# A change to a kernel

A Trainium2 kernel in raw Bass. Each change is traced through the code before it is run; then its result is given, and at the end why.

## The inputs

From the reference program:

~~~python
D_MODEL = 1024
BATCH = 1
SEQ = 1024
DEPTH = 1
SSM_WIDTH = 512
SSM_GROUP = 16
SSM_GROUPS = SSM_WIDTH // SSM_GROUP
SSM_STATE = 64
STEP_MIN = 0.001
STEP_MAX = 0.1
RET_HEADS = 4
RET_DK = 128
RET_DV = 256
RET_QK_WIDTH = RET_HEADS * RET_DK
RET_V_WIDTH = RET_HEADS * RET_DV
RET_CHUNK = 128
ROPE_BASE = 10000.0
D_FF = 4 * D_MODEL
EPS = 1e-6
IN_WIDTH = SSM_WIDTH + 2 * RET_QK_WIDTH + 2 * RET_V_WIDTH + 2 * D_MODEL
IN_SPLITS = (
    SSM_WIDTH,
    SSM_WIDTH + RET_QK_WIDTH,
    SSM_WIDTH + 2 * RET_QK_WIDTH,
    SSM_WIDTH + 2 * RET_QK_WIDTH + RET_V_WIDTH,
    SSM_WIDTH + 2 * RET_QK_WIDTH + 2 * RET_V_WIDTH,
    SSM_WIDTH + 2 * RET_QK_WIDTH + 2 * RET_V_WIDTH + D_MODEL,
)
kernel_name = "hybrid_s5_retention_gated_trunk"
_drawn_inputs = setup_inputs
def setup_inputs(seed: int = 0) -> dict:
    key = jax.random.key(seed)
    ks = jax.random.split(key, 24)
    f32 = jnp.float32
    nrm = lambda k, shape, scale: jax.random.normal(k, shape, f32) * scale
    G, P, C = SSM_GROUPS, SSM_STATE, SSM_GROUP
    x = jax.random.normal(ks[0], (BATCH, SEQ, D_MODEL), f32)
    w_in = nrm(ks[1], (DEPTH, D_MODEL, IN_WIDTH), D_MODEL ** -0.5)
    lam_re = -0.5 + nrm(ks[2], (DEPTH, G, P), 0.01)
    lam_im = math.pi * jnp.broadcast_to(jnp.arange(P, dtype=f32), (DEPTH, G, P)) + nrm(ks[3], (DEPTH, G, P), 0.01)
    b_re = nrm(ks[4], (DEPTH, G, P, C), (2.0 * C) ** -0.5)
    b_im = nrm(ks[5], (DEPTH, G, P, C), (2.0 * C) ** -0.5)
    c_re = nrm(ks[6], (DEPTH, G, C, P), (2.0 * P) ** -0.5)
    c_im = nrm(ks[7], (DEPTH, G, C, P), (2.0 * P) ** -0.5)
    d_skip = nrm(ks[8], (DEPTH, SSM_WIDTH), 1.0)
    log_step = jax.random.uniform(ks[9], (DEPTH, G), f32, math.log(STEP_MIN), math.log(STEP_MAX))
    w_glu = nrm(ks[10], (DEPTH, SSM_WIDTH, SSM_WIDTH), SSM_WIDTH ** -0.5)
    b_glu = nrm(ks[11], (DEPTH, SSM_WIDTH), 0.01)
    w_proj_ssm = nrm(ks[12], (DEPTH, SSM_WIDTH, D_MODEL), SSM_WIDTH ** -0.5)
    w_proj_ret = nrm(ks[13], (DEPTH, RET_V_WIDTH, D_MODEL), RET_V_WIDTH ** -0.5)
    w_out = nrm(ks[14], (DEPTH, D_MODEL, D_MODEL), D_MODEL ** -0.5)
    norm_mix = 1.0 + nrm(ks[15], (DEPTH, D_MODEL), 0.02)
    norm_mlp = 1.0 + nrm(ks[16], (DEPTH, D_MODEL), 0.02)
    w_up = nrm(ks[17], (DEPTH, D_MODEL, D_FF), D_MODEL ** -0.5)
    w_down = nrm(ks[18], (DEPTH, D_FF, D_MODEL), D_FF ** -0.5)
    norm_final = 1.0 + nrm(ks[19], (D_MODEL,), 0.02)
    return {"x": x, "w_in": w_in, "lam_re": lam_re, "lam_im": lam_im,
            "b_re": b_re, "b_im": b_im, "c_re": c_re, "c_im": c_im,
            "d_skip": d_skip, "log_step": log_step, "w_glu": w_glu, "b_glu": b_glu,
            "w_proj_ssm": w_proj_ssm, "w_proj_ret": w_proj_ret, "w_out": w_out,
            "norm_mix": norm_mix, "norm_mlp": norm_mlp, "w_up": w_up, "w_down": w_down,
            "norm_final": norm_final}
def setup_inputs(seed=0):
    import zlib
    import numpy as np
    out = dict(_drawn_inputs(seed))
    spreads = {}
    factors = {'lam_re': 64.0,
     'lam_im': 37.744,
     'b_re': 52.496,
     'b_im': 53.168,
     'c_re': 53.048,
     'c_im': 53.04,
     'log_step': 38.336,
     'b_glu': 45.957,
     'norm_mix': 3.938,
     'norm_mlp': 3.286,
     'norm_final': 8.182}
    for name, (base, spread) in spreads.items():
        noise = np.random.default_rng([zlib.crc32(name.encode()), seed]).standard_normal(out[name].shape)
        drawn = base * np.exp(spread * noise) if base else spread * noise
        out[name] = __import__('jax').numpy.asarray(drawn.astype(out[name].dtype))
    for name, factor in factors.items():
        out[name] = (out[name] * factor).astype(out[name].dtype)
    return out
~~~

## The kernel

This version passes the check below. Parts that the changes do not touch are left out, as marked.

~~~python
from contextlib import ExitStack
import concourse.bass as bass
from concourse import mybir
F32 = mybir.dt.float32
F32R = mybir.dt.float32r
BF16 = mybir.dt.bfloat16
I32 = mybir.dt.int32
ALU = mybir.AluOpType
ACT = mybir.ActivationFunctionType
P = 128
SEQ = 1024
D = 1024
KT = D // P
NCH = SEQ // P
HALF = 512
# ... lines 16 to 25 left out
NT = SEQ // T
# ... lines 27 to 30 left out
HEADS, DK, DV = 4, 128, 256
# ... lines 32 to 38 left out
LD_U, LD_GATE, LD_GLU, LD_PA, LD_RET, LD_PB, LD_OUT, LD_MLP = 0, 4, 20, 22, 26, 50, 58, 66
GR_U, GR_GATE, GR_GLU, GR_PA, GR_RET, GR_PB, GR_OUT, GR_MLP = 0, 1, 5, 6, 8, 16, 18, 20
# ... lines 41 to 65 left out
STEPS_PAIR = 2 * NCH
LD_PAIR, OUT_PAIR = 12, 24
PER_WIN = 11
def pooled(n):
    return n + 1 - 4 * MT
# ... lines 71 to 83 left out
def build(nc, t):
    with ExitStack() as ctx:
# ... lines 86 to 89 left out
        ident = sb("ident", [P, P])
# ... lines 91 to 123 left out
        with ExitStack() as r:
            z_hi = sb("z_hi", [P, KT, SEQ], F32R, r)
            z_lo = sb("z_lo", [P, KT, SEQ], F32R, r)
        with ExitStack() as r:
            h_res = sb("h_res", [P, NCH, D], F32, r)
            hid_hi = sb("hid_hi", [P, FT, SEQ], F32R, r)
            dw_hi = sb("dw_hi", [P, 2, FT, HALF], F32R, r)
            dw_lo = sb("dw_lo", [P, 2, FT, HALF], F32R, r)
            with ExitStack() as q:
                hid_lo = sb("hid_lo", [P, FT, SEQ], F32R, q)
            zb = sb("zb", [P, 2, D], F32, r)
        ctx.enter_context(nc.sbuf_tensor("region1", [P, 2 * KT * SEQ], F32))
# ... lines 136 to 152 left out
        y_raw = sb("y_raw", [P, MT, SEQ], F32, ph)
# ... lines 154 to 170 left out
        with ExitStack() as r:
# ... lines 172 to 183 left out
            with ExitStack() as q:
                y_ch = sb("y_ch", [P, SEQ], F32, q)
            hst = sb("hst", [P, 2, QP, NT + 1], F32, r)
            ta = sb("ta", [P, SEQ], F32, r)
            tb = sb("tb", [P, SEQ], F32, r)
        with ExitStack() as r:
            glu_s = sb("glu_s", [P, MT, HALF], F32, r)
            y_hl = sb("y_hl", [P, MT, 2, SEQ], F32R, r)
# ... lines 192 to 195 left out
        with ExitStack() as r:
# ... lines 197 to 209 left out
            yb = sb("yb", [P, DV], F32, r)
            oss = sb("oss", [P, 2], F32, r)
            ors = sb("ors", [P, 1], F32, r)
            yb_raw = sb("yb_raw", [P, KT, SEQ], F32, r)
        with ExitStack() as r:
            m_hi = sb("m_hi", [P, KT, SEQ], F32R, r)
            m_lo = sb("m_lo", [P, KT, SEQ], F32R, r)
# ... lines 217 to 229 left out
        aux = ctx.enter_context(nc.psum_tensor("aux", [P, 4, HALF], F32))
        u_dram = nc.dram_tensor("u_dram", (MT, P, T, NT), F32, kind="Internal").ap()
        y_dram = nc.dram_tensor("y_dram", (MT, P, T, NT), F32, kind="Internal").ap()
        gate_dram = nc.dram_tensor("gate_dram", (2 * KT, P, SEQ), F32, kind="Internal").ap()
        ma_dram = nc.dram_tensor("ma_dram", (KT, P, SEQ), F32, kind="Internal").ap()
# ... lines 235 to 263 left out
        chain_v = sem("chain_v")
# ... lines 265 to 305 left out
        yb_ready = sem("yb_ready")
        yb_turned = sem("yb_turned")
        yb_stored = sem("yb_stored")
# ... lines 309 to 337 left out
        stored = sem("stored")
# ... lines 339 to 346 left out
        def _(sp):
# ... lines 348 to 373 left out
            halves = [slice(gp * STATE, (gp + 1) * STATE) for gp in range(2)]
# ... lines 375 to 409 left out
            for base, w in ((LD_PB, w_pb), (LD_OUT, w_o)):
# ... lines 411 to 444 left out
            for p, c in enumerate(DOWN_ORDER[:-1]):
                if p == NCH - 2:
                    sp.wait_ge(f_done, 1)
                    sp.dma_start(out_rows[:, DOWN_ORDER[-1], 0:HALF], h_res[:, DOWN_ORDER[-1], 0:HALF])\
                      .then_inc(stored, 16)
                sp.wait_ge(f_scaled, p + 1)
                sp.dma_start(out_rows[:, c, :], h_res[:, c, :]).then_inc(stored, 16)
            sp.wait_ge(stored, 16 * (NCH + 1))
        @block.gpsimd
        def _(pool):
# ... lines 455 to 482 left out
            def regular(n, gr, i, seen, freed):
                split(raw[n % 2], 16 * (seen + 1), n % 2, gr % 2, 2 * i, pooled(n), freed=freed if i == 0 else None)
# ... lines 485 to 517 left out
            for i in range(4):
                n = LD_PB + i
                cast(raw[n % 2], 16 * (g_slot + i // 2 + 1), n % 2, GR_PB % 2, 2 * i, freed=OUT_PB - 8 if i == 0 else None)
            pool.wait_ge(lo_done, SP_YB + KT)
            for base, gr in ((LD_PB, GR_PB), (LD_OUT, GR_OUT)):
                for j in range(1 if base == LD_PB else 0, 2):
                    for i in range(4):
                        n = base + 4 * j + i
                        regular(n, gr + j, i, g_slot + (n - LD_PB) // 2, OUT_PB + 8 * (gr + j - GR_PB) - 8)
            def plain_split(n, dst_hi, dst_lo, done):
                s = n % 2
                pool.wait_ge(raw[s], 16 * (g_slot + (n - LD_PB) // 2 + 1))
# ... lines 530 to 536 left out
            for i in range(2):
                n = LD_MLP + i
                plain_split(n, flat(pw_hi[:, KH * i:KH * i + KH, :]), flat(pw_lo[:, KH * i:KH * i + KH, :]), pooled(n))
            for j in range(2):
                n = LD_MLP + 2 + j
                plain_split(n, flat(dw_hi[:, j, :, :]), flat(dw_lo[:, j, :, :]), pooled(n))
            pc = Chain(pool, pool_step)
            def win_block(g, first):
# ... lines 545 to 547 left out
                seen = g_slot + (LD_MLP - LD_PB) // 2 + 2 * N_PLAIN
# ... lines 549 to 588 left out
        def _(pe):
# ... lines 590 to 626 left out
            def turn_x(c):
# ... lines 628 to 631 left out
                for b in range(2):
# ... lines 633 to 640 left out
                    for q in range(4):
# ... lines 642 to 645 left out
                        else:
                            mm = nc.tensor.transpose(out, x, ident[:])
                    mm.then_inc(z_turned, 1)
            def turn_prm():
# ... lines 650 to 652 left out
                nc.tensor.transpose(aux[:, 3, 0:40], prm[0:40, :], ident[0:40, 0:40])
                nc.tensor.transpose(aux[:, 3, 40:40 + PAIRS], prm[STATE:STATE + PAIRS, :],
                                    ident[STATE:STATE + PAIRS, STATE:STATE + PAIRS]).then_inc(prm_turned, 1)
            def turn_c():
                pe.wait_ge(par_in, 16 * 8)
                for ri in range(2):
                    for m in range(MT):
                        mm = nc.tensor.transpose(aux[:, ri, m * P:(m + 1) * P], c_raw[:, ri, m, :], ident[:])
# ... lines 661 to 666 left out
            nc.tensor.transpose(aux[:, 0, 0:KT], nm_raw[:], ident[0:KT, 0:KT]).then_inc(nm_turned, 1)
# ... lines 668 to 680 left out
            def batch(b, steps):
                def gate(o):
# ... lines 683 to 686 left out
                    cs = slice(d % 2 * P, (d % 2 + 1) * P)
# ... lines 688 to 695 left out
                def turn_ab():
# ... lines 697 to 699 left out
                    for ri, src in enumerate((abr, abi)):
                        for q in range(QP):
                            mm = nc.tensor.transpose(aux[:, ri, q * P:(q + 1) * P],
                                                     src[:, q, :, :].rearrange("p t c -> p (t c)"), ident[:])
                    mm.then_inc(ab_turned, 1)
                def impulse():
                    for g in range(GB):
                        q, gp = g // 2, g % 2
                        rows = slice(gp * STATE, (gp + 1) * STATE)
# ... lines 709 to 725 left out
                def outputs():
# ... lines 727 to 732 left out
                    for q in range(QP):
                        for ri, mat in enumerate((car, can)):
                            for gp in range(2):
                                rows = slice(gp * STATE, (gp + 1) * STATE)
# ... lines 737 to 761 left out
                        if j == 0 and d == 0:
                            pe.wait_ge(lo_done, SP_YA + 4 * (half + 1))
                        features(n, (GR_PA + j) % 2, MT, d * P, y_hi, y_lo, half,
                                 w_wait=LD_PA + 2 * j + 1 if half == 0 and d == 0 else None)
            def g_part(p, c, k):
                n = OUT_RET + OUT_PAIR * p + c
                slot = GR_RET + 3 * p & 1
                if k == 0:
                    pe.wait_ge(out_free, n - 3)
                if c == 0 and k % 2 == 0:
                    pe.wait_ge(w_ready, LD_RET + LD_PAIR * p + k // 2 + 1)
                mm = three(acc[:, n % 4, :], z_hi[:, k, c * P:(c + 1) * P], z_lo[:, k, c * P:(c + 1) * P],
                           w_hi[:, slot, k, :], w_lo[:, slot, k, :], k == 0, k == KT - 1)
                if k == KT - 1:
                    mm.then_inc(out_ready, 1)
            def qkv_part(p, s, k):
                n = OUT_RET + OUT_PAIR * p + NCH + s
                e, c = s // NCH, s % NCH
                slot = GR_RET + 3 * p + 1 + e & 1
                if k == 0:
                    pe.wait_ge(out_free, n - 3)
                if c == 0 and k % 2 == 0:
                    pe.wait_ge(w_ready, LD_RET + LD_PAIR * p + 4 * (e + 1) + k // 2 + 1)
                mm = three(acc[:, n % 4, :], z_hi[:, k, c * P:(c + 1) * P], z_lo[:, k, c * P:(c + 1) * P],
                           w_hi[:, slot, k, :], w_lo[:, slot, k, :], k == 0, k == KT - 1)
                if k == KT - 1:
                    mm.then_inc(out_ready, 1)
            def pb_first(k):
                pe.wait_ge(yb_lo, k + 1)
                pb_outputs(k, (0, 2))
            def pb_second(k):
                pe.wait_ge(lo_done, SP_YB + k + 1)
                pb_outputs(k, (1, 3))
            def pb_outputs(k, outs):
                slot = GR_PB % 2
                if k % 2 == 0:
                    pe.wait_ge(w_ready, LD_PB + k // 2 + 1)
                for o in outs:
                    d, half = o // 2, o % 2
                    if k == 0:
                        wait_bank(OUT_PB + o)
                    mm = three(acc[:, (OUT_PB + o) % 4, :], w_hi[:, slot, k, d * P:(d + 1) * P],
                               w_lo[:, slot, k, d * P:(d + 1) * P], z_hi[:, k, half * HALF:(half + 1) * HALF],
                               z_lo[:, k, half * HALF:(half + 1) * HALF], k == 0, k == KT - 1)
                    if k == KT - 1:
                        mm.then_inc(out_ready, 1)
            def pair(p, more):
                t0 = STEPS_PAIR * p
                def cnt(s):
                    return t0 + s + 1
                def updates(s):
# ... lines 813 to 820 stand in the diff
                    pe.wait_ge(qkt_ready, cnt(s))
                    nc.tensor.matmul(aux[:, 1, 0:P], qkt[:, 1, :], qkt[:, 0, :], start=True, stop=True)\
                      .then_inc(scores, 1)
                    if s % NCH < NCH - 1:
                        if updates(s) >= 1:
                            pe.wait_ge(state_ready, updates(s))
                        nc.tensor.matmul(aux[:, 3, 0:DV], kvk[:, s % 2, :], vv[:, s % 2, :], start=True, stop=True)
                def attend(s):
                    c = s % NCH
                    pe.wait_ge(prob_ready, cnt(s))
                    if t0 + s >= 1:
                        pe.wait_ge(yb_ready, cnt(s - 1))
                    mm = nc.tensor.matmul(aux[:, 2, 0:DV], prob[:], vv[:, s % 2, :], start=True, stop=(c == 0))
                    if c >= 1:
                        pe.wait_ge(state_ready, updates(s))
                        mm = nc.tensor.matmul(aux[:, 2, 0:DV], qkt[:, 0, :], state[:], start=False, stop=True)
# ... lines 837 to 844 stand in the diff
                    for k in range(KT):
                        if tail < 0:
                            qkv_part(p, s, k)
                        elif more:
                            g_part(p + 1, tail, k)
                        elif k in (2, 5, 7) and tail < 2:
                            i = 3 * tail + k // 3
                            if i == 0:
                                pb_first(0)
                            if i < N_EARLY - 1:
                                pb_first(i + 1)
                            if 1 <= i < N_EARLY:
                                pb_second(i - 1)
                            if i == N_EARLY - 1:
                                pb_second(i)
                            if i == N_EARLY:
# ... lines 861 to 870 stand in the diff
                            score(s - 1)
                if more:
                    for c in range(3, NCH):
                        for k in range(KT):
                            g_part(p + 1, c, k)
                else:
                    for k in (6, 7):
                        pe.wait_ge(lo_done, SP_YB + k + 1)
                        pb_outputs(k, range(4))
            for c in range(NCH):
                for k in range(KT):
                    g_part(0, c, k)
            for p in range(N_PAIR):
                pair(p, p < N_PAIR - 1)
            for j in range(2):
                for d in range(4):
                    for half in range(2):
                        n = OUT_PB + 8 * j + 2 * d + half
                        if n < OUT_PB + 4:
                            continue
                        slot = (GR_PB + j) % 2
                        wait_bank(n)
                        for k in range(KT):
                            if d == 0 and half == 0 and k % 2 == 0:
                                pe.wait_ge(w_ready, LD_PB + 4 * j + k // 2 + 1)
                            mm = three(acc[:, n % 4, :], w_hi[:, slot, k, d * P:(d + 1) * P],
                                       w_lo[:, slot, k, d * P:(d + 1) * P], z_hi[:, k, half * HALF:(half + 1) * HALF],
                                       z_lo[:, k, half * HALF:(half + 1) * HALF], k == 0, k == KT - 1)
                        mm.then_inc(out_ready, 1)
            def turn_z2(c):
                pe.wait_ge(z2_scaled, c + 1)
                for b in range(2):
                    n = 2 * c + b
                    if n >= 4:
                        pe.wait_ge(lo_done, SP_Z2 + n - 3)
                    for q in range(4):
                        k = 4 * b + q
                        mm = nc.tensor.transpose(aux[:, n % 4, q * P:(q + 1) * P], zb[:, c % 2, k * P:(k + 1) * P],
                                                 ident[:])
                    mm.then_inc(z2_turned, 1)
            for j in range(2):
                for c in range(NCH):
                    n = OUT_OUT + 8 * j + c
                    slot = (GR_OUT + j) % 2
                    wait_bank(n)
                    for k in range(KT):
                        if n == OUT_OUT:
                            pe.wait_ge(lo_done, SP_M + 2 * k + 2)
                        if c == 0 and k % 2 == 0:
                            pe.wait_ge(w_ready, LD_OUT + 4 * j + k // 2 + 1)
                        mm = three(acc[:, n % 4, :], m_hi[:, k, c * P:(c + 1) * P], m_lo[:, k, c * P:(c + 1) * P],
# ... lines 922 to 969 left out
            def win_block(g, first, last=False):
                a = {"A11": (m_hi[:, 0:KH, 0:HALF], m_lo[:, 0:KH, 0:HALF]),
                     "A12": (m_hi[:, KH:KT, 0:HALF], m_lo[:, KH:KT, 0:HALF]),
                     "A22": (m_hi[:, KH:KT, HALF:SEQ], m_lo[:, KH:KT, HALF:SEQ]),
                     "S1": (m_hi[:, 0:KH, HALF:SEQ], m_lo[:, 0:KH, HALF:SEQ]),
# ... lines 975 to 998 left out
        def _(act):
            def hi_split(dst, src):
                nc.scalar.activation(dst, src, ACT.Copy).then_inc(hi_done, 1)
            act.dma_start(ident[:], t["ident"]).then_inc(ident_in, 16)
# ... lines 1003 to 1016 left out
            def diag_x(c):
# ... lines 1018 to 1021 left out
                nc.scalar.activation(diag[:, c, :], ident[:], ACT.Copy, scale=rs1[:, c:c + 1]).then_inc(diag_ready, 1)
            def weigh_u(i, halves=(0, 1)):
                act.wait_ge(raw[i % 2], 16 * (i // 2 + 1))
                for j in halves:
                    w, k = stage[:, i % 2, j * HALF:(j + 1) * HALF], 2 * i + j
                    ins = nc.scalar.activation(w, w, ACT.Copy, scale=nm[:, k:k + 1])
                if 1 in halves:
                    ins.then_inc(u_weighed, 1)
            def scale_x(c):
                act.wait_ge(x_rooted, c)
                nc.scalar.activation(x_in[:, c, :], x_in[:, c, :], ACT.Copy, scale=rs1[:, c:c + 1]).then_inc(x_scaled, 1)
# ... lines 1033 to 1035 left out
            nc.scalar.activation(nm[:], aux[:, 0, 0:KT], ACT.Copy).then_inc(nm_ready, 1)
# ... lines 1037 to 1049 left out
            nc.scalar.activation(prm[STATE:STATE + PAIRS, :].rearrange("p (e s) -> p e s", e=2),
                                 ls_raw[STATE:STATE + PAIRS, 0:2].unsqueeze(2).broadcast_to([PAIRS, 2, STATE]),
                                 ACT.Copy).then_inc(ls_wide, 1)
# ... lines 1053 to 1060 left out
            nc.scalar.activation(coef[:, 0:2, :], aux[:, 3, 0:2 * PAIRS].rearrange("p (i q) -> p i q", i=2), ACT.Copy)
            nc.scalar.activation(skip_glu[:], aux[:, 3, 2 * PAIRS:40].rearrange("p (i m) -> p i m", i=2), ACT.Copy)
            nc.scalar.activation(coef[:, 2, :], aux[:, 3, 40:40 + PAIRS], ACT.Copy).then_inc(prm_ready, 1)
# ... lines 1064 to 1071 left out
            def gate_round(b, i):
                n = LD_GATE + i
                act.wait_ge(raw[n % 2], b * 32 + 16 * (n // 2 + 1))
                for j in range(4):
                    k = 4 * (i % 2) + j
                    ins = nc.scalar.activation(gate_tile(w_hi, i)[:, j, :], gate_raw(n)[:, j, :], ACT.Copy,
                                               scale=nm[:, k:k + 1])
                ins.then_inc(gate_hi, 1)
            def take_ct():
                act.wait_ge(ct_turned, 1)
                for ri, dst in enumerate((ctr, cti)):
                    for gp in range(2):
                        rows = slice(gp * STATE, (gp + 1) * STATE)
                        src = aux[rows, ri, :].rearrange("p (m q e c) -> p m q e c", q=QP, e=2, c=CH)[:, :, :, gp, :]
                        ins = nc.scalar.activation(dst[rows, :, :].rearrange("p (m q) c -> p m q c", m=MT), src, ACT.Copy)
                        ins.then_inc(ct_ready, 1) if ri == 1 and gp == 1 else None
            for n in range(8):
# ... lines 1089 to 1091 left out
                ch_ins = nc.scalar.activation(u_all[:, m, :, half * w:(half + 1) * w],
                                              acc[:, n % 4, :].rearrange("p (c j) -> p j c", j=T), ACT.Copy)
# ... lines 1094 to 1110 left out
            def batch(b, steps):
# ... lines 1112 to 1120 left out
                def store_y():
                    act.wait_ge(y_prod, b + 1)
                    nc.scalar.activation(y_blk[:].rearrange("p (q e) s -> p e q s", e=2),
                                         aux[:, 2:4, :].rearrange("p e (q s) -> p e q s", q=QP), ACT.Copy)\
# ... lines 1125 to 1129 left out
                for o in range(8):
# ... lines 1131 to 1133 left out
                    if o == steps[0]:
# ... lines 1135 to 1138 left out
                        nc.scalar.activation(abt[:].rearrange("p r q s -> p r (q s)"), aux[:, 0:2, :], ACT.Copy)\
                          .then_inc(ab_ready, 1)
                        nc.scalar.activation(toep[0:CH, :, :].rearrange("p (b g) s -> p b (g s)", b=2),
                                             aux[0:CH, 2:4, :], ACT.Copy).then_inc(kern_ready, 1)
# ... lines 1143 to 1179 left out
                    if half == 1:
                        act.wait_ge(out_free, OUT_GLU + m + 1)
                    nc.scalar.activation(glu_s[:, m, :], acc[:, n % 4, :], ACT.Sigmoid, bias=bglu[:, m:m + 1])\
                      .then_inc(glu_sig, 1)
                act.wait_ge(out_ready, OUT_GLU + MT * (half + 1))
                for m in range(MT):
                    n = half * MT + m
                    act.wait_ge(out_free, OUT_GLU + n + 1)
                    hi_split(y_hi[:, m, half * HALF:(half + 1) * HALF], y_raw[:, m, half * HALF:(half + 1) * HALF])
            act.dma_start(rope[:], t["rope"].rearrange("(c p) f -> p c f", p=P)).then_inc(ret_in, 16)
            act.dma_start(gam[:], t["gam"]).then_inc(ret_in, 16)
            act.dma_start(mask[:], t["mask"]).then_inc(ret_in, 16)
            order = [(j, half, d) for j in range(2) for half in range(2) for d in range(4)]
            def load_ga(n):
                j, half, d = order[n]
                i = (n + MT) % GA
                act.dma_start(ga_t[i], gate_dram[4 * j + d, :, half * HALF:(half + 1) * HALF])\
                   .then_inc(ga_in[i], 16)
            load_ga(0)
            load_ga(1)
            act.wait_ge(out_free, OUT_GLU + 8)
            for n in range(2, GA):
                load_ga(n)
            for n, (j, half, d) in enumerate(order):
                i = (n + MT) % GA
                act.wait_ge(out_free, OUT_PA + n + 1)
                act.dma_start(ma_dram[4 * j + d, :, half * HALF:(half + 1) * HALF], ga_t[i])\
                   .then_inc(ma_sent[i], 16)
                if n >= 2 and n - 2 + GA < len(order):
                    act.wait_ge(ma_sent[(n - 2 + MT) % GA], 16 * ((n - 2) // GA + 1))
                    load_ga(n - 2 + GA)
            act.wait_ge(lo_done, SP_YA + 8)
            act.wait_ge(ret_in, 48)
            def g_sigmoid(p, c):
                n = OUT_RET + OUT_PAIR * p + c
                act.wait_ge(out_ready, n + 1)
                nc.scalar.activation(silu_g[:, c, :], acc[:, n % 4, :], ACT.Sigmoid).then_inc(sig_g, 1)
            def pair(p, more):
                t0 = STEPS_PAIR * p
                def cnt(s):
                    return t0 + s + 1
                def take_qkv(s):
                    h = 2 * p + s // NCH
                    n = OUT_RET + OUT_PAIR * p + NCH + s
                    act.wait_ge(out_ready, n + 1)
                    nc.scalar.activation(qk[:, s % 2, 0, :], acc[:, n % 4, 0:DK], ACT.Copy, scale=gam[:, h:h + 1])
                    nc.scalar.activation(qk[:, s % 2, 1, :], acc[:, n % 4, DK:2 * DK], ACT.Copy,
                                         scale=gam[:, h + HEADS:h + HEADS + 1])
                    nc.scalar.activation(vv[:, s % 2, :], acc[:, n % 4, 2 * DK:], ACT.Copy).then_inc(out_free, 1)
                def take_yb(s):
# ... lines 1230 to 1236 stand in the diff
                    nc.scalar.activation(aux[:, 2, DV:HALF], aux[:, 2, 0:DV], ACT.Square, accum_out=oss[:, s % 2:s % 2 + 1])\
                      .then_inc(o_ss, 1)
                def take_qkt(s):
                    act.wait_ge(qk_turned, cnt(s))
                    nc.scalar.activation(qkt[:].rearrange("p a s -> p (a s)"), aux[:, 0, 0:2 * P], ACT.Copy)\
                      .then_inc(qkt_ready, 1)
                def hi_yb(k, cols=slice(0, SEQ)):
                    dst, src = z_hi[:, k, cols], yb_raw[:, k, cols]
                    if cols.stop == HALF:
                        nc.scalar.activation(dst, src, ACT.Copy).then_inc(yb_hi, 1)
                    elif cols.stop < SEQ:
                        nc.scalar.activation(dst, src, ACT.Copy).then_inc(hi_part, 1)
                    else:
                        hi_split(dst, src)
                act.wait_ge(out_free, OUT_RET + OUT_PAIR * p + NCH)
                for s in range(1, STEPS_PAIR + 4):
                    tail = s - STEPS_PAIR
                    if tail <= 0:
                        take_qkv(s - 1)
# ... lines 1256 to 1269 stand in the diff
                    if more and tail >= 1:
                        g_sigmoid(p + 1, tail - 1)
                    if tail == 0 and not more:
                        for k in range(2, KT - 2):
                            hi_yb(k, slice(HALF if k < N_EARLY else 0, SEQ))
                    elif tail == 1 and not more:
                        act.wait_ge(yb_stored, NCH * HEADS - 1)
                        for k in (KT - 2, KT - 1):
                            hi_yb(k, slice(0, SEQ - P))
                    elif tail == 2 and not more:
                        act.wait_ge(yb_stored, NCH * HEADS)
                        for k in (KT - 2, KT - 1):
                            hi_yb(k, slice(SEQ - P, SEQ))
                if more:
                    for c in range(3, NCH):
                        g_sigmoid(p + 1, c)
            for c in range(NCH):
                g_sigmoid(0, c)
            for i in range(GA):
                act.wait_ge(ma_sent[i], 16 * len([n for n in range(len(order)) if (n + MT) % GA == i]))
            def block_of(n):
                return n // 2, n % 2
            def load_gb(n):
                d, half = block_of(n)
                act.dma_start(gb_t[:, n % 2, :], gate_dram[KT + d, :, half * HALF:(half + 1) * HALF])\
                   .then_inc(gb_in[n % 2], 16)
            def load_ma(n):
                d, half = block_of(n)
                act.dma_start(ma_t[:], ma_dram[d, :, half * HALF:(half + 1) * HALF]).then_inc(ma_in, 16)
            load_gb(0)
            load_gb(1)
            load_ma(0)
            for p in range(N_PAIR):
                pair(p, p < N_PAIR - 1)
            for n in range(16):
                d, half = block_of(n)
                act.wait_ge(merged, n + 1)
                if n + 1 < 16:
                    load_ma(n + 1)
                hi_split(m_hi[:, d, half * HALF:(half + 1) * HALF], gb_t[:, n % 2, :])
                if n + 2 < 16:
                    act.wait_ge(lo_done, SP_M + n + 1)
                    load_gb(n + 2)
            act.wait_ge(out_ready, OUT_OUT)
            act.wait_ge(lo_done, SP_M + 16)
            for c in range(NCH):
                act.dma_start(h_res[:, c, :], x_rows[:, c, :]).then_inc(xr_in[c], 16)
            nmlp_row = t["norm_mlp"]
            act.wait_ge(out_ready, OUT_OUT + 8)
            act.dma_start(nmlp[:], bass.AP(tensor=nmlp_row.tensor, offset=0, ap=[[0, P], [1, D]])).then_inc(nmlp_in, 16)
# ... lines 1320 to 1337 left out
            def s_hi(n, dst, src):
                act.wait_ge(s_raw, n)
                nc.scalar.activation(dst, src, ACT.Copy).then_inc(s_cast, 1)
# ... lines 1341 to 1348 left out
            def second_hi(i, dst):
                act.wait_ge(raw[i % 2], 16 * (LD_RET // 2 + HEADS + (LD_MLP - LD_PB) // 2 + 2 + i // 2 + 1))
                nc.scalar.activation(dst, stage[:, i % 2, :], ACT.Copy).then_inc(second_cast, 1)
# ... lines 1352 to 1363 left out
            for u in range(2):
                nc.scalar.activation(m_hi[:, 2 * u:2 * u + 2, HALF:SEQ], s1_sum[:, 2 * u:2 * u + 2, :], ACT.Copy)\
                  .then_inc(s_cast, 1)
            for u in range(2):
                act.wait_ge(s_done, 5 + u)
                act.wait_ge(s_raw, 7 + u)
                nc.scalar.activation(s4_hi[:, 2 * u:2 * u + 2, :], s4_sum[:, 2 * u:2 * u + 2, :], ACT.Copy)\
                  .then_inc(s_cast, 1)
            def win_block(g, last=False):
# ... lines 1373 to 1375 left out
                nc.scalar.activation(tmp[:, 0, :], aux[:, 0, :], ACT.Copy).then_inc(p1_in, 1)
# ... lines 1377 to 1385 left out
            def dw_hi_part(g, j):
                act.wait_ge(raw[j], g * 32 + 16 * (LD_RET // 2 + HEADS + (LD_MLP - LD_PB) // 2 + 2 * N_PLAIN + 2))
                nc.scalar.activation(dw_hi[:, j, :, :].rearrange("p k c -> p (k c)"), stage[:, j, :], ACT.Copy)\
# ... lines 1389 to 1398 left out
            def scale_f(p):
                act.wait_ge(f_done_pool, p + 1)
                act.wait_ge(f_rstd, p // 2 + 1)
                nc.scalar.activation(h_res[:, DOWN_ORDER[p], :], h_res[:, DOWN_ORDER[p], :], ACT.Copy,
                                     scale=rs2[:, p:p + 1]).then_inc(f_scaled, 1)
            def square_half(j):
                act.wait_ge(out_free, OUT_WIN + 16 * (N_WIN - 1) + 15 + j)
                act.wait_ge(f_ss, NCH - 1)
                hs = slice(j * HALF, (j + 1) * HALF)
# ... lines 1408 to 1425 left out
            act.dma_start(out_rows[:, DOWN_ORDER[-1], HALF:D], h_res[:, DOWN_ORDER[-1], HALF:D]).then_inc(stored, 16)
        @block.vector
        def _(dve):
# ... lines 1429 to 1433 left out
            def weight_lo(n, slot, u0, done):
                dve.wait_ge(hi_pool, done)
                V.tensor_tensor(w_lo[:, slot, u0:u0 + 2, :].rearrange("p k c -> p (k c)"), stage[:, n % 2, :],
                                w_hi[:, slot, u0:u0 + 2, :].rearrange("p k c -> p (k c)").bitcast(F32), ALU.subtract)\
                 .then_inc(w_ready, 1)
# ... lines 1439 to 1650 left out
            def powers(pr, pi, i0, count):
                n = 1
                while n < count:
                    src, dst, top = slice(i0, i0 + n), slice(i0 + n, i0 + 2 * n), slice(i0 + n - 1, i0 + n)
# ... lines 1655 to 1711 left out
            def scan(b):
# ... lines 1713 to 1724 left out
                for ri in range(2):
                    for q in range(QP):
                        seg = slice(q * NT, (q + 1) * NT)
# ... lines 1728 to 1737 left out
            def gelu(b, more):
# ... lines 1739 to 1746 left out
                if more:
# ... lines 1748 to 1757 left out
            def phases():
# ... lines 1759 to 1761 left out
                while n < NT:
                    if n in (8, 64):
                        unit(sr, si)
                    parts_of = 1 if n * 2 * PAIRS <= SEQ else 2
                    step_of = PAIRS // parts_of
                    for p0 in range(0, PAIRS, step_of):
                        ps = slice(p0, p0 + step_of)
# ... lines 1769 to 1804 left out
            for half in range(2):
                hs = slice(half * HALF, (half + 1) * HALF)
# ... lines 1807 to 1815 left out
            def ret_lo(p, e, i):
                n = LD_RET + LD_PAIR * p + 4 * e + i
                weight_lo(n, GR_RET + 3 * p + e & 1, 2 * i, pooled(n))
            for n in range(16):
# ... lines 1820 to 1823 left out
                if n in (9, 10, 12, 13):
                    ret_lo(0, 0, (9, 10, 12, 13).index(n))
# ... lines 1826 to 1829 left out
                V.tensor_tensor(silu_g[:, c, :], acc[:, n % 4, :], silu_g[:, c, :], ALU.mult).then_inc(out_free, 1)
            def pair(p, more):
                t0 = STEPS_PAIR * p
                def cnt(s):
                    return t0 + s + 1
                def rotate(s):
                    dve.wait_ge(out_free, OUT_RET + OUT_PAIR * p + NCH + s + 1)
                    c = s % NCH
                    src = qk[:, s % 2, :, :].rearrange("p a (b d) -> p (a b) d", b=2)
                    cos = rope[:, c, 0:DK // 2].unsqueeze(1).broadcast_to([P, 4, DK // 2])
                    sin = rope[:, c, DK // 2:].unsqueeze(1).broadcast_to([P, 4, DK // 2])
                    V.tensor_tensor(rc[:].rearrange("p a b d -> p (a b) d"), src, cos, ALU.mult)
                    link(V.tensor_tensor(rsn[:].rearrange("p a b d -> p (a b) d"), src, sin, ALU.mult))
                    for a, dst in ((0, rot[:, 0, :, :]),
                                   (1, kvk[:, s % 2, :].rearrange("p (b d) -> p b d", b=2))):
                        V.tensor_tensor(dst[:, 0, :], rc[:, a, 0, :], rsn[:, a, 1, :], ALU.subtract)
                        ins = V.tensor_tensor(dst[:, 1, :], rsn[:, a, 0, :], rc[:, a, 1, :], ALU.add)
                    ins.then_inc(rotated, 1)
                def decay(s):
                    dve.wait_ge(scores, cnt(s))
                    V.tensor_tensor(prob[:], aux[:, 1, 0:P], mask[:, 2 * p + s // NCH, :], ALU.mult)\
                     .then_inc(prob_ready, 1)
                def norm_o(s):
                    e, c = s // NCH, s % NCH
                    h = 2 * p + e
                    dve.wait_ge(o_ready, cnt(s))
                    if c == NCH - 1:
                        pass
                    elif c == 0:
                        V.tensor_copy(state[:], aux[:, 3, 0:DV]).then_inc(state_ready, 1)
                    else:
                        V.scalar_tensor_tensor(out=state[:], in0=state[:], scalar=gam[:, h + 2 * HEADS:h + 2 * HEADS + 1],
                                               in1=aux[:, 3, 0:DV], op0=ALU.mult, op1=ALU.add).then_inc(state_ready, 1)
                    dve.wait_ge(o_ss, cnt(s))
                    rstd(ors[:, 0:1], oss[:, s % 2:s % 2 + 1], DV)
                    V.scalar_tensor_tensor(out=yb[:], in0=aux[:, 2, 0:DV], scalar=ors[:, 0:1],
                                           in1=silu_g[:, c, e * DV:(e + 1) * DV], op0=ALU.mult, op1=ALU.mult)\
                     .then_inc(yb_ready, 1)
                    dve.wait_ge(yb_ready, cnt(s))
                def lo_yb(k):
                    dve.wait_ge(hi_done, SP_YB + k + 1)
                    cols = slice(HALF if k < N_EARLY else 0, SEQ)
                    lo_split(z_lo[:, k, cols], yb_raw[:, k, cols], z_hi[:, k, cols])
                def lo_early(k):
                    dve.wait_ge(yb_hi, k + 1)
                    cols = slice(0, HALF)
                    V.tensor_tensor(z_lo[:, k, cols], yb_raw[:, k, cols], z_hi[:, k, cols].bitcast(F32),
                                    ALU.subtract).then_inc(yb_lo, 1)
                for s in range(1, STEPS_PAIR + 2):
                    tail = s - STEPS_PAIR
                    if tail <= 0:
# ... lines 1881 to 1886 stand in the diff
                        lo_yb(1)
# ... lines 1888 to 1900 stand in the diff
                    if tail == 0 and not more:
                        for k in range(3, KT - 2):
                            lo_yb(k)
                if more:
                    for c in range(NCH):
                        g_silu(p + 1, c)
                        if c < 4:
                            ret_lo(p + 1, 1, c)
                else:
                    for i, k in enumerate((KT - 2, KT - 1)):
                        cols = slice(0, SEQ - P)
                        dve.wait_ge(hi_part, i + 1)
                        V.tensor_tensor(z_lo[:, k, cols], yb_raw[:, k, cols], z_hi[:, k, cols].bitcast(F32),
                                        ALU.subtract)
                    for k in (KT - 2, KT - 1):
                        cols = slice(SEQ - P, SEQ)
                        dve.wait_ge(hi_done, SP_YB + k + 1)
                        lo_split(z_lo[:, k, cols], yb_raw[:, k, cols], z_hi[:, k, cols])
            for c in range(NCH):
                g_silu(0, c)
                if 2 <= c < 6:
                    ret_lo(0, 1, c - 2)
            for p in range(N_PAIR):
                pair(p, p < N_PAIR - 1)
            dve.wait_ge(out_free, OUT_PB)
            for n in range(16):
                d, half = n // 2, n % 2
                hs = slice(half * HALF, (half + 1) * HALF)
                dve.wait_ge(out_ready, OUT_PB + n + 1)
                dve.wait_ge(gb_in[n % 2], 16 * (n // 2 + 1))
                V.tensor_tensor(gb_t[:, n % 2, :], acc[:, n % 4, :], gb_t[:, n % 2, :], ALU.mult).then_inc(out_free, 1)
                dve.wait_ge(out_free, OUT_PB + n + 1)
                dve.wait_ge(ma_in, 16 * (n + 1))
                V.tensor_tensor(gb_t[:, n % 2, :], gb_t[:, n % 2, :], ma_t[:], ALU.add).then_inc(merged, 1)
                dve.wait_ge(hi_done, SP_M + n + 1)
                lo_split(m_lo[:, d, hs], gb_t[:, n % 2, :], m_hi[:, d, hs])
            def add_h(n, c, j):
                dve.wait_ge(out_ready, n + 1)
                hs = slice(j * HALF, (j + 1) * HALF)
                return V.tensor_tensor(h_res[:, c, hs], h_res[:, c, hs], acc[:, n % 4, :], ALU.add)
            for c in range(NCH):
                dve.wait_ge(xr_in[c], 16)
                add_h(OUT_OUT + c, c, 0).then_inc(out_free, 1)
            dve.wait_ge(nmlp_in, 16)
            def norm_z2(c):
                if c >= 2:
                    dve.wait_ge(z2_turned, 2 * (c - 1))
                V.scalar_tensor_tensor(out=zb[:, c % 2, :], in0=h_res[:, c, :], scalar=rs2[:, c:c + 1], in1=nmlp[:],
                                       op0=ALU.mult, op1=ALU.mult).then_inc(z2_scaled, 1)
            def lo_z2(c):
                for b in range(2):
# ... lines 1952 to 1990 left out
            def lo_s1(u):
                s_lo(5 + u, m_lo[:, 2 * u:2 * u + 2, HALF:SEQ], raw_pair(s1_sum, u), m_hi[:, 2 * u:2 * u + 2, HALF:SEQ])
            def lo_s(n, hi, lo, src, u):
                s_lo(n, lo[:, 2 * u:2 * u + 2, :], raw_pair(src, u), hi[:, 2 * u:2 * u + 2, :])
            def down(n0, order):
                for j in range(2):
                    for p, c in enumerate(order):
                        n = n0 + 8 * j + p
                        dve.wait_ge(out_ready, n + 1)
                        hs = slice(j * HALF, (j + 1) * HALF)
# ... lines 2001 to 2003 left out
            def plain_block(f):
                n0 = OUT_MLP + PLAIN_OUT * f
                dve.wait_ge(out_free, n0)
                for n in range(4):
                    q, half = n % FT, n // FT
                    hs = slice(half * HALF, (half + 1) * HALF)
# ... lines 2010 to 2023 left out
                for j, p in down(n0 + 4, range(NCH)):
                    if f == 0 and j == 0 and p in (1, 3):
                        ks = slice(KH * (p // 2), KH * (p // 2) + KH)
# ... lines 2027 to 2051 left out
            def win_block(g, last):
# ... lines 2053 to 2060 left out
                def lo(i, src, q, half):
                    hs = slice(half * HALF, (half + 1) * HALF)
# ... lines 2063 to 2096 left out
            def last_rows(n0):
                def add_row(p, j):
                    i, c, hs = 2 * p + j, DOWN_ORDER[p], slice(j * HALF, (j + 1) * HALF)
# ... lines 2100 to 2165 left out
                for j in range(2):
                    hs = slice(j * HALF, (j + 1) * HALF)
# ... lines 2168 to 2177 left out
def tables():
    import numpy as np
    inv = (10000.0 ** (-np.arange(0, DK, 2, dtype=np.float64) / DK)).astype(np.float32)
    ang = (np.arange(SEQ, dtype=np.float32)[:, None] * inv[None, :]).astype(np.float64)
# ... lines 2182 to 2188 left out
    return {"rope": rope, "gam": gam, "mask": mask, "ident": np.eye(P, dtype=np.float32)}
def kernel(**inputs):
# ... lines 2191 to 2198 left out
    t["out"] = nc.dram_tensor("out", (1, SEQ, D), F32, kind="ExternalOutput").ap()
    build(nc, t)
    return run_bass_kernel_spmd(nc, [{"in_" + name: a for name, a in arrays.items()}], core_ids=[0]).results[0]["out"]
~~~

## The check

Each version is built for the chip and then run in the instruction-level simulator with its race detector on. The run must end, and the outputs must be finite and agree with the reference within bounds. A version can fail by a data race, a semaphore race, a deadlock, NaN or inf, wrong values, a read of memory that it has not written, or a refusal by the build. The simulator fills memory that was never written with NaN and refuses most reads of bytes that still belong to an earlier tile.

## Change 1, to the kernel above

~~~diff
--- before.py
+++ after.py
@@ -813,8 +813,9 @@
                     return (t0 + s) // NCH * (NCH - 1) + s % NCH
                 def turn_qk(s):
                     pe.wait_ge(rotated, cnt(s))
-                    if t0 + s >= 2:
-                        pe.wait_ge(yb_stored, cnt(s - 2))
+                    stored = cnt(s - 3) if s >= 2 else t0
+                    if stored >= 1:
+                        pe.wait_ge(yb_stored, stored)
                     nc.tensor.transpose(aux[:, 0, 0:P], rot[:, 0, :, :].rearrange("p a b -> p (a b)"), ident[:])
                     nc.tensor.transpose(aux[:, 0, P:2 * P], kvk[:, s % 2, :], ident[:]).then_inc(qk_turned, 1)
                 def score(s):
@@ -837,8 +838,10 @@
                     mm.then_inc(o_ready, 1)
                 def turn_yb(s):
                     pe.wait_ge(yb_ready, cnt(s))
+                    if t0 + s >= 1:
+                        pe.wait_ge(yb_stored, cnt(s - 1))
                     for e in range(2):
-                        mm = nc.tensor.transpose(aux[:, 0, e * P:(e + 1) * P], yb[:, e * P:(e + 1) * P], ident[:])
+                        mm = nc.tensor.transpose(aux[:, 0, (2 + e) * P:(3 + e) * P], yb[:, e * P:(e + 1) * P], ident[:])
                     mm.then_inc(yb_turned, 1)
                 for s in range(STEPS_PAIR + 3):
                     tail = s - STEPS_PAIR
@@ -861,10 +864,11 @@
                                 turn_yb(STEPS_PAIR - 1)
                                 pe.wait_ge(lo_done, SP_YB + i + 1)
                                 pb_outputs(i, range(4))
-                        if k == 0 and s >= 3 and (more or tail < 2):
-                            turn_yb(s - 3)
-                        if k == 0 and 2 <= s <= STEPS_PAIR + 1:
-                            attend(s - 2)
+                        if k == (4 if more or tail < 1 else 0):
+                            if s >= 3 and (more or tail < 2):
+                                turn_yb(s - 3)
+                            if 2 <= s <= STEPS_PAIR + 1:
+                                attend(s - 2)
                         if k == 4 and 1 <= s <= STEPS_PAIR:
                             turn_qk(s - 1)
                         if k == 6 and 1 <= s <= STEPS_PAIR:
@@ -1230,7 +1234,7 @@
                     h, c = 2 * p + s // NCH, s % NCH
                     act.wait_ge(yb_turned, cnt(s))
                     nc.scalar.activation(yb_raw[:, 2 * h:2 * h + 2, c * P:(c + 1) * P],
-                                         aux[:, 0, 0:2 * P].rearrange("p (e s) -> p e s", e=2), ACT.Copy)\
+                                         aux[:, 0, 2 * P:].rearrange("p (e s) -> p e s", e=2), ACT.Copy)\
                       .then_inc(yb_stored, 1)
                 def square_o(s):
                     act.wait_ge(o_ready, cnt(s))
@@ -1256,14 +1260,14 @@
                     if tail == 0 and not more:
                         act.wait_ge(out_ready, OUT_PB)
                         hi_yb(0, slice(HALF, SEQ))
+                    if 2 <= s <= STEPS_PAIR + 1:
+                        square_o(s - 2)
+                    if tail <= 0:
+                        take_qkt(s - 1)
+                    if tail == 0 and not more:
+                        hi_yb(1, slice(HALF, SEQ))
                     if s >= 3 and s - 3 < STEPS_PAIR:
                         take_yb(s - 3)
-                    if 2 <= s <= STEPS_PAIR + 1:
-                        square_o(s - 2)
-                    if tail == 0 and not more:
-                        hi_yb(1, slice(HALF, SEQ))
-                    if tail <= 0:
-                        take_qkt(s - 1)
                     if not more:
                         for k in EARLY_YB.get(s, ()):
                             hi_yb(k, slice(0, HALF))
@@ -1881,6 +1885,13 @@
                         rotate(s - 1)
                     if tail == 0 and not more:
                         lo_yb(0)
+                    if 3 <= s <= 6:
+                        ret_lo(p, 2, s - 3)
+                    if 11 <= s <= 14:
+                        if more:
+                            ret_lo(p + 1, 0, s - 11)
+                        else:
+                            weight_lo(LD_PB + s - 11, GR_PB % 2, 2 * (s - 11), pooled(LD_PB + s - 11))
                     if s >= 2:
                         norm_o(s - 2)
                     if tail == 0 and not more:
@@ -1888,13 +1899,6 @@
                         lo_yb(2)
                     if tail <= 0:
                         decay(s - 1)
-                    if 2 <= s <= 5:
-                        ret_lo(p, 2, s - 2)
-                    if 10 <= s <= 13:
-                        if more:
-                            ret_lo(p + 1, 0, s - 10)
-                        else:
-                            weight_lo(LD_PB + s - 10, GR_PB % 2, 2 * (s - 10), pooled(LD_PB + s - 10))
                     if not more:
                         for k in EARLY_YB.get(s, ()):
                             lo_early(k)
~~~

### Trace

1. The diff in order.
 - `turn_qk`: the `yb_stored` threshold falls from `cnt(s - 2)` to `cnt(s - 3)` for s >= 2, and is `t0` for s < 2. It writes aux bank 0, columns 0:256.
 - `turn_yb`: gains a wait `yb_stored >= cnt(s - 1)`. Output moves from columns 0:256 to 256:512 of bank 0.
 - PE loop: `turn_yb(s-3)` and `attend(s-2)` move from k=0 to k=4, except in the last pair when tail >= 1.
 - `take_yb`: reads `aux[:, 0, 2 * P:]`.
 - ACT order: now `square_o`, `take_qkt`, `hi_yb(1)`, `take_yb`.
 - DVE: weight-low work moves from s=2..5 and 10..13 (after `decay`) to 3..6 and 11..14 (before `norm_o`).

2. Names and shapes. `stored` inside `turn_qk` is a local of that function and hides the semaphore only there, where it is not used. `(2+e)*P:(3+e)*P` gives 256:384 and 384:512, exactly what `take_yb` reads as [128, 2, 128]. The output stays inside one 2 KiB bank. ACT may read PSUM and PE may write it.

3. Can `turn_qk` collide in bank 0 with `take_yb`? Disjoint columns do not help, since the Trainium skill (PSUM page) says two engines in one bank and quadrant collide at any address. At iteration s, PE issues at k=4 `turn_yb(s-3)`, `attend(s-2)`, `turn_qk(s-1)`. `turn_qk(s-1)` waits only for `cnt(s-4)`, so nothing on PE holds it behind `take_yb(s-3)`. On ACT, however, `take_qkt(s-1)` now comes first, with `act.wait_ge(qk_turned, cnt(s))`. `take_yb(s-3)` therefore reads after both q/k transposes have completed. The new ACT order carries this.

4. The other bank 0 pairs at a middle trip, pair 0, s=8.
 - `turn_yb(5)` waits for yb_stored 5, so `take_yb(4)` has finished.
 - `take_qkt(6)`, of trip 7, finished before PE passed `score(6)`, which waits on `qkt_ready`.
 - `turn_qk(7)` waits for `cnt(4)` = 5, the same value.
 - ACT then does `take_qkt(7)` and `take_yb(5)`.
 - In trip 9, `turn_yb(6)` waits for 6.
 Every read of bank 0 is fenced from the next write.

5. First trips of pair 0: `turn_qk(0)`, `(1)` and `(2)` have threshold 0 and skip the wait; no `take_yb` exists before trip 3. `turn_yb(0)` at s=3 skips its wait; the last bank 0 reader is `take_qkt(1)`, already met by `score(1)`. Pair 1, t0=16: `turn_qk(0)` and `turn_qk(1)` wait for 16, `turn_qk(2)` for `cnt(-1)` = 16, and `turn_yb(0)` for 16. `take_yb(15)` of pair 0 runs at ACT s=18 after PE's `turn_yb(15)` at s=18, k=4, so 16 arrives.

6. Does the later attend or reordered ACT break single buffers?
 - `qkt`: `attend(s-2)` reads it, and `take_qkt(s-1)` writes it after ACT's `square_o(s-2)` has seen `o_ready`.
 - `yb`: `turn_yb(s-3)` still precedes `attend(s-2)`, whose `o_ready` gates `norm_o(s-2)`.
 - `prob`: `decay(s-1)` follows `norm_o(s-2)` on DVE.
 - Bank 1: `attend(s-2)` waits on `prob_ready` before `score(s-1)`.
 - `vv`: `take_qkv(s-1)` follows `square_o(s-3)` of the trip before.
 - `kvk`: `rotate(s-1)` follows `norm_o(s-3)`, which waited for `attend(s-3)`, after that slot's score.
 - `oss`: `square_o(s-2)` follows `o_ready`, and `attend(s-2)` waited for `yb_ready` of s-3, so the reader of s-4 is finished.

7. Same-engine read after write on ACT: `hi_yb` reads `yb_raw` written by `take_yb`, and the weaker threshold now proves only `take_yb(s-4)` complete at trip s. The `EARLY_YB` table is left out. Only k=4 among the early rows comes from pair 1 if `N_EARLY` is 5, the value at which i=0..5 covers rows 0..5. Its first half needs `take_yb(3)`. The early write covers `z_hi[:, k, 0:HALF]`, which qkv for head 3 still reads through s=11, so in a passing kernel the early entries lie at s >= 11. `take_yb(3)` is long proven by then. The late rows wait explicitly: 31 for `take_yb(14)`, 32 for `take_yb(15)`.

8. Last pair, s=16, as a deadlock question. PE at k=2 runs `pb_first(0)` and `pb_first(1)`, now ahead of `attend(14)`. They need yb_lo 1 and 2. If `lo_early(1)` were at s=16 it would sit behind `decay(15)`, which needs `score(15)` at k=6; the old order would have hung too, so these entries are earlier. At k=4: `turn_yb(13)`, `attend(14)`, `turn_qk(15)`; at k=5 `pb_second(0)` needs `lo_yb(0)`, before `norm_o` on DVE, with `hi_yb(0)` first on ACT. ACT: `square_o(14)`, `take_qkt(15)`, `hi_yb(1)`, `take_yb(13)`, then `hi_yb(2..5)`. DVE: `norm_o(14)`, `lo_yb(1)`, `lo_yb(2)`, `decay(15)`. PE at k=6 needs `qkt_ready`, at k=7 `lo_yb(1)`. No cycle.

9. s=17, k=0: `turn_yb(14)` waits for yb_stored 30, from `take_yb(13)` in ACT trip 16, and `attend(15)` needs `decay(15)`. At k=7 `turn_yb(15)` waits for 31, from `take_yb(14)` in ACT trip 17; that ACT trip needs only k=0 work. `take_yb(15)` follows in ACT trip 18. It drains.

10. The mid-tail of pair 0: `g_part(1, c)` for c >= 3 waits on `out_free` from `g_silu(1, 0)`, after `norm_o(15)`, which needs only PE s=17, k=4. `g_sigmoid(1, 7)` overwrites `silu_g` row 7 after `take_yb(15)`, which follows `yb_ready` 16.

11. Weight lows. `ret_lo(p, 2, ·)` ends at trip 6, while PE asks for it at s=8. `ret_lo(1, 0, ·)` and the LD_PB lows end at trip 14, before s=16. The order of `w_ready` counts is kept, each still waits `hi_pool`, and a later write to a reused `w_lo` slot cannot meet an earlier reader. Their inputs do not depend on the neighbouring `rotate` or `norm_o`. The SP stage-load lines are left out; the counts they could wait for are unchanged.

12. Weighing. No fault was found. The riskiest new access is `take_yb(s-3)` reading bank 0 while `turn_qk(s-1)` writes the same bank; `act.wait_ge(qk_turned, cnt(s))` in `take_qkt`, placed ahead of it, closes it. The remaining doubt is in omitted tables. The forecast is a pass.

Verdict before the run: it passes the check (chance of passing: 90 in 100).

### Result

The version passed the check. It also gave the right result on a Trainium2 chip.

## Why change 1 passed

A near version failed with a data race:

~~~text
RaceCondition: Single-core race (core 0)
WRITE(yb) without proper synchronization with prior op READ(yb) which is PE instruction #1966, but this WRITE is only synchronized with PE instructions through #1965.
Prior Instruction I-2712 :  PE Matmult wait:S[yb_ready]>=1 out=[dt.float32@aux_set+256:[[2048, 128], [1, 128]]] in=[dt.float32@ident_set:[[128, 128], [1, 128]], dt.float32@yb_set:[[256, 128], [1, 128]]] start_tensor_calc=True stop_tensor_calc=True is_transpose=True tile_size=(128, 128) tile_position=(0, 0) 
[cut]
~~~

From that version to this one:

~~~diff
--- before.py
+++ after.py
@@ -866,8 +866,8 @@
                                 pb_outputs(i, range(4))
                         if k == (4 if more or tail < 1 else 0):
+                            if s >= 3 and (more or tail < 2):
+                                turn_yb(s - 3)
                             if 2 <= s <= STEPS_PAIR + 1:
                                 attend(s - 2)
-                            if s >= 3 and (more or tail < 2):
-                                turn_yb(s - 3)
                         if k == 4 and 1 <= s <= STEPS_PAIR:
                             turn_qk(s - 1)
~~~

The delicate place is the single buffer `yb`. `turn_yb(s - 3)` reads it on PE, and `norm_o(s - 2)` overwrites it on DVE. DVE never waits for that read by name. It waits `o_ready` at `cnt(s - 2)`, raised by the last matmul of `attend(s - 2)`, then `o_ss`.

In this version `turn_yb(s - 3)` stands before `attend(s - 2)` under the same `k` condition. The Trainium skill's TensorE page says that matmuls complete in program order, so `o_ready` also proves the transposes of `yb` done.

The near version issues `attend(s - 2)` first. Its message shows this: the write of `yb` is synchronized with PE only through #1965, while the read is #1966. That read is a transpose to `aux_set+256` behind `yb_ready>=1`, which is the first half of `turn_yb(0)`. #1965 is likely the matmul of `attend(1)`, and the write is likely that of `norm_o(1)`; the message names neither. The rule comes from the code's semaphores and the message.

Bank 0 of `aux` is the other risk. In `take_qkt`, `act.wait_ge(qk_turned, cnt(s))` now precedes `take_yb(s - 3)`, so ACT reads the bank only after `turn_qk(s - 1)` is complete. The next writers wait on `yb_stored`.

The trace in hindsight. The forecast was right. Step 6 decided it for `yb`: "`turn_yb(s-3)` still precedes `attend(s-2)`, whose `o_ready` gates `norm_o(s-2)`", exactly what the near version breaks. Steps 3 and 4 closed bank 0.

Step 10 is false: "`g_part(1, c)` for c >= 3 waits on `out_free` from `g_silu(1, 0)`". For c = 3 the threshold n - 3 is OUT_RET + 24, which the last `take_qkv` of pair 0 meets; the dependence on `g_silu(1, 0)` starts at c = 4.

Step 7 rested on the left-out `EARLY_YB` and an inferred `N_EARLY`. Step 8 used the same guess for when the early rows run, and step 11 left the SP loads unseen. The simulator pass settles these for the checker, and the correct chip result shows that the run ends with right values.

To carry over. When reads and matmuls are moved together within an engine's queue, check for each single buffer that its last read is still issued before the instruction whose semaphore lets the next writer start. A swap of two neighbouring calls can lose protection that no wait states by name.
